# A change to a kernel

A Trainium2 kernel in Tile. Each change is traced through the code before it is run; then its result is given, and at the end why.

## The inputs

From the reference program:

~~~python
D_MODEL = 1024
BATCH = 1
SEQ = 256
DEPTH = 2
CHUNK = 64
SSD_HEAD_DIM = 64
SSD_WIDTH = D_MODEL // 2
SSD_HEADS = SSD_WIDTH // SSD_HEAD_DIM
SSD_GROUPS = 2
SSD_HPG = SSD_HEADS // SSD_GROUPS
SSD_STATE = 64
SSD_CONV = 4
SSD_XBC = SSD_WIDTH + 2 * SSD_GROUPS * SSD_STATE
RWKV_HEAD_DIM = 64
RWKV_WIDTH = D_MODEL // 4
RWKV_HEADS = RWKV_WIDTH // RWKV_HEAD_DIM
RWKV_DECAY_RANK = 32
RWKV_ICLR_RANK = 32
RWKV_GATE_RANK = 64
RWKV_SPLITS = [RWKV_WIDTH, RWKV_WIDTH, RWKV_WIDTH, RWKV_DECAY_RANK, RWKV_ICLR_RANK, RWKV_GATE_RANK]
RWKV_IN = sum(RWKV_SPLITS)
RWKV_GN_EPS = 64e-5
GLA_VALUE_DIM = 64
GLA_WIDTH = D_MODEL // 4
GLA_HEADS = GLA_WIDTH // GLA_VALUE_DIM
GLA_KEY_DIM = GLA_VALUE_DIM // 2
GLA_QK_WIDTH = GLA_HEADS * GLA_KEY_DIM
GLA_GATE_RANK = 16
GLA_GATE_TEMP = 16.0
MIX_WIDTH = SSD_WIDTH + RWKV_WIDTH + GLA_WIDTH
IN_SPLITS = [SSD_WIDTH, SSD_XBC, SSD_HEADS, RWKV_IN, GLA_QK_WIDTH, GLA_QK_WIDTH, GLA_WIDTH, GLA_WIDTH, GLA_GATE_RANK]
N_GROUPS = 4
~~~

The reference program's inputs, by name, type and shape:

~~~text
x: float32 [1, 256, 1024]
ln_in_g: float32 [1024]
ln_in_b: float32 [1024]
w_in: float32 [2, 1024, 2968]
ssd_conv_w: float32 [2, 4, 768]
ssd_conv_b: float32 [2, 768]
ssd_dt_bias: float32 [2, 8]
ssd_a_log: float32 [2, 8]
ssd_d: float32 [2, 8]
ssd_norm_g: float32 [2, 512]
rwkv_mu: float32 [2, 896]
rwkv_w0: float32 [2, 256]
rwkv_w2: float32 [2, 32, 256]
rwkv_a0: float32 [2, 256]
rwkv_a2: float32 [2, 32, 256]
rwkv_g2: float32 [2, 64, 256]
rwkv_k_k: float32 [2, 256]
rwkv_k_a: float32 [2, 256]
rwkv_r_k: float32 [2, 4, 64]
rwkv_ln_g: float32 [2, 256]
rwkv_ln_b: float32 [2, 256]
gla_w_a2: float32 [2, 16, 128]
gla_b_a: float32 [2, 128]
gla_norm_g: float32 [2, 256]
w_out: float32 [2, 1024, 1024]
ln1_g: float32 [2, 1024]
ln1_b: float32 [2, 1024]
moe_w_rg: float32 [2, 1024, 4]
moe_b_rg: float32 [2, 4]
moe_w_re: float32 [2, 1024, 32]
moe_b_re: float32 [2, 32]
moe_w_gate: float32 [2, 32, 1024, 512]
moe_w_up: float32 [2, 32, 1024, 512]
moe_w_down: float32 [2, 32, 512, 1024]
ln2_g: float32 [2, 1024]
ln2_b: float32 [2, 1024]
~~~

## The kernel

This version passes the check below. Parts that the changes do not touch are left out, as marked.

~~~python
import math
from contextlib import ExitStack, nullcontext
import concourse.bass as bass
import concourse.tile as tile
from concourse import mybir
from concourse.bass import ds
from concourse._compat import with_exitstack
F32 = mybir.dt.float32
F32R = mybir.dt.float32r
I32 = mybir.dt.int32
AF = mybir.ActivationFunctionType
OP = mybir.AluOpType
AX = mybir.AxisListType
# ... lines 14 to 24 stand in the diff
CAP_R = 2.5
KW = 0.7
# ... lines 27 to 35 stand in the diff
ZZ = "r"
COLS = dict(r=(1288, 256), v=(1800, 256), bc=(1024, 256), x0=(512, 256), x1=(768, 256), gg=(2696, 256), z0=(0, 256),
            z1=(256, 256), gk=(2312, 128), gv=(2440, 256))
# ... lines 39 to 45 stand in the diff
WE = 1
# ... lines 47 to 55 stand in the diff
SUBV = 2
SV = 4
QO = (1, 0, 0, 1)
ALPHA = math.sqrt(2.0)
CDEC = math.exp(-0.5)
PP = {}
_o = 0
for _n, _c in [("cw", 24), ("cb", 6), ("sng", 4), ("mu", 7), ("w0", 2), ("a0", 2), ("kk", 2),
               ("ka", 2), ("rk", 2), ("lng", 2), ("lnb", 2), ("ba", 1), ("gng", 2), ("D", 4),
               ("g1", 8), ("b1", 8), ("gx", 8), ("bx", 8)]:
# ... lines 66 to 70 left out
for _n, _c in [("ident", 128), ("eps", 6), ("sel", 8), ("ones", 128), ("strict", 128), ("blk", 128),
               ("iota", 64), ("big", 72), ("sel16", 8)]:
# ... lines 73 to 81 left out
def hybrid_trunk(ctx, tc, x, w_in, w_sm, pp, sw, rows, w_r, lnv, cst, w_out,
                 w_gate, w_up, w_down, out, dbg=None, stages=None):
    nc = tc.nc
    const = ctx.enter_context(tc.tile_pool(name="const", bufs=1))
    ring = ctx.enter_context(tc.tile_pool(name="ring", bufs=NR))
    hring = ctx.enter_context(tc.tile_pool(name="hring", bufs=NH))
    wk = ctx.enter_context(tc.tile_pool(name="wk", bufs=1))
    sm = ctx.enter_context(tc.tile_pool(name="sm", bufs=SMB))
    psp = ctx.enter_context(tc.tile_pool(name="psp", bufs=8, space=bass.MemoryType.PSUM))
    def shaped(t, shape):
# ... lines 92 to 97 left out
        elif len(shape) == 3:
            v = v.rearrange("p (a b c) -> p a b c", a=shape[0], b=shape[1])
        elif len(shape) == 4:
# ... lines 101 to 103 left out
    def ps(*shape, tag=None):
        t = tag or cur[0]
        t = "r" if t == "x" else t
        return shaped(psp.tile([128, 512], F32, tag="ps_" + t, name="ps", bufs=PB[t]), shape)
    def w512(*shape, name="w", tag=None):
        t = tag or cur[0]
        return shaped(wk.tile([128, 512], F32, tag="w_" + t, name=name, bufs=WB[t]), shape)
# ... lines 111 to 116 stand in the diff
        return sm.tile([128, n], dt, tag=name, name=name, bufs=bufs)
    mm = nc.tensor.matmul
    tabs = {AF.Tanh, AF.Silu, AF.Exp, AF.Ln}
    last_t = [None]
    def chain_t(i):
        if last_t[0] is not None:
            after(i, last_t[0])
        last_t[0] = i
    def act(out, in_, func, **kw):
        i = nc.scalar.activation(out, in_, func, **kw)
        if func in tabs:
            chain_t(i)
        return i
# ... lines 130 to 134 left out
    V = nc.vector
    G = nc.gpsimd
    class Line:
        def __init__(self, eng):
            self.eng, self.last = eng, None
# ... lines 140 to 143 left out
        def put(self, i):
            if self.last is not None:
                after(i, self.last)
            self.last = i
            return i
    Q = dict(P=Line(nc.tensor), A=Line(nc.scalar), V=Line(V), G=Line(G))
    flat = lambda a: a.rearrange("p a b -> p (a b)")
    def dump(name, ap):
        if dbg and name in dbg:
            nc.sync.dma_start(out=dbg[name], in_=ap)
    def dump_h(name, h):
        if dbg and name in dbg:
# ... lines 156 to 162 stand in the diff
    C = const.tile([128, NCC], F32, name="C")
    P = const.tile([128, L, NPP], F32, name="P")
    ROWS = const.tile([128, L, 52], F32, name="ROWS")
    nc.sync.dma_start(out=C[:, 0:NC0], in_=cst[:, 0:NC0])
    nc.sync.dma_start(out=P, in_=pp.rearrange("l p n -> p l n"))
    def constants(l, i, k):
# ... lines 169 to 171 left out
        elif i == 1:
# ... lines 173 to 175 left out
                nc.sync.dma_start(out=C[:, NC0:NCC], in_=cst[:, NC0:NCC])
        elif i == 2:
            for j in range(2):
                k[j] = w512(512, name="CM", tag="r")
                nc.sync.dma_start(out=k[j], in_=cst[:, NCC + 512 * j:NCC + 512 * (j + 1)])
# ... lines 181 to 186 stand in the diff
    ident = c("ident", 128)
    ones = c("ones", 128)
    strict = c("strict", 128)
    blk = c("blk", 128)
    eps_kk, eps_gn, eps_rms, eps_ln, one_c, mhalf = (c("eps", 1, i) for i in range(6))
    HS = [slice(0, 64), slice(64, 128)]
# ... lines 193 to 198 stand in the diff
    def stats(h, t, n):
        if t not in half:
            half[t] = small(2 * 6, "bst%d" % t).rearrange("p (c s) -> p c s", c=2), set()
        half[t][1].add(n)
        i = V.bn_stats(out=half[t][0][:, n, :], in_=h[t][n])
        if t and scaled[0] is not None:
            after(i, scaled[0])
    def norm_stats(h, t):
# ... lines 207 to 209 left out
        stv = half.pop(t)[0]
        mv = small(2, "bmv%d" % t)
        rs = small(3, "brs%d" % t)
        V.bn_aggr(out=mv, in_=flat(stv))
# ... lines 214 to 217 left out
    def normalize(h, dst, t, st=None):
# ... lines 219 to 224 left out
        act(dst[t][1], h[t][1], AF.Identity, scale=rstd, bias=nm)
    DP = const.tile([128, L, 41], F32, name="DP")
    def setup():
        G.tensor_copy(out=IDR.bitcast(F32R), in_=ident)
        for l in range(L):
# ... lines 230 to 232 left out
            for o, n, k in ((15, "D", 4), (19, "sng", 4), (23, "gng", 2)):
                G.tensor_scalar(DP[:, l, o:o + k], p_(l, n, 0, k), 0.5, None, op0=OP.mult)
            G.tensor_scalar(DP[:, l, 25:41], p_(l, "g1", 0, 16), ALPHA, None, op0=OP.mult)
            G.tensor_scalar(DP[:, l, 13:15], p_(l, "ka", 0, 2), -0.5, 1.0, op0=OP.mult, op1=OP.add)
    last_x = [None, None]
    rows_gb = []
    def transposed(src, h, g, b, between):
        pt = [ps(2, 256, tag="rrrs"[kq]) for kq in range(4)]
        st = [norm_stats(src, t) for t in range(2)]
        for t in range(2):
            normalize(src, h, t, st[t])
# ... lines 244 to 250 stand in the diff
                if kq % 2:
                    V.tensor_scalar(o[kq][:, a], pt[kq][:, a], g[:, k:k + 1], b[:, k:k + 1], op0=OP.mult, op1=OP.add)
                else:
                    act(o[kq][:, a], pt[kq][:, a], AF.Identity, scale=g[:, k:k + 1], bias=b[:, k:k + 1])
        def parts(kq):
            if kq % 2:
                last_x[kq // 2] = act(hi[kq].bitcast(F32R), o[kq], AF.Copy)
            else:
                V.tensor_copy(out=hi[kq].bitcast(F32R), in_=o[kq])
            (G if kq in XG else V).tensor_tensor(out=lo[kq].bitcast(F32R), in0=o[kq], in1=hi[kq], op=OP.subtract)
        for kq in (0, 2):
            evac(kq)
            evac(kq + 1)
            parts(kq)
            parts(kq + 1)
        between()
        return [(hi[k // 2][:, k % 2].bitcast(F32R), lo[k // 2][:, k % 2].bitcast(F32R), o[k // 2][:, k % 2]) for k in range(8)]
    def affine(h, gi):
        for n in range(2):
            for i, op in ((0, OP.mult), (1, OP.add)):
                r = w512(512, name="lnv", tag="d")
                nc.scalar.dma_start(out=r, in_=bass.AP(tensor=lnv.tensor, offset=lnv.offset + (gi + i) * D + n * 512,
                                                       ap=[[0, 128], [1, 512]]))
                for t in range(2):
# ... lines 275 to 288 stand in the diff
                mm(p, lhsT=ones[q:q + 1], rhs=r[q:q + 1])
# ... lines 290 to 296 stand in the diff
            (nc.scalar if QO[2 * t + n] else nc.sync).dma_start(out=out[0, t * 128:(t + 1) * 128, n * 512:(n + 1) * 512], in_=o[t][n])
        def shifted(t, n, eng):
            i = eng.scalar_tensor_tensor(o[t][n], o[t][n], st[t][1], rows[n][1], op0=OP.mult, op1=OP.add)
            store(t, n)
            return i
# ... lines 302 to 306 left out
        act(o[0][1], h[0][1], AF.Identity, scale=rstd, bias=nm)
        after(G.tensor_tensor(out=o[0][1], in0=o[0][1], in1=rows[1][0], op=OP.mult), powed[0])
# ... lines 309 to 315 left out
    def slot():
        return ring.tile([128, 2048], F32, tag="w", name="wslot")
    nsub = [0]
    last = [None]
    def split(w, eng=None):
        n = w.shape[1:]
        hi = shaped(hring.tile([128, 1024], F32, tag="wh", name="whi"), n)
        i = act(hi.bitcast(F32R), w, AF.Copy)
        if last[0] is not None:
            after(i, last[0])
        last[0] = i
        nsub[0] += 1
        if eng is None:
            eng = G if nsub[0] % SUBV == 0 and nsub[0] > SV else V
        lo = shaped(hring.tile([128, 1024], F32, tag="wh", name="wlo"), n)
        i = eng.tensor_tensor(out=lo.bitcast(F32R), in0=w, in1=hi, op=OP.subtract)
        if eng is V and normed[0] is not None:
            after(i, normed[0])
        return hi.bitcast(F32R), lo.bitcast(F32R)
    def mm3(out, lhs, rhs, start, stop):
        return (mm(out, lhsT=lhs[0], rhs=rhs[0], start=start, stop=False),
                mm(out, lhsT=lhs[0], rhs=rhs[1], start=False, stop=False),
                mm(out, lhsT=lhs[1], rhs=rhs[0], start=False, stop=stop))
    def load_in(l, c0, n):
        v = slot()[:, 0:8 * n]
        nc.sync.dma_start(out=v.rearrange("p (k c) -> p k c", k=8),
                          in_=w_in[l, :, c0:c0 + n].rearrange("(k p) c -> p k c", p=128))
# ... lines 343 to 354 stand in the diff
        if order[0]:
            if order[0] is not True:
                after(i, order[0])
# ... lines 358 to 381 stand in the diff
        def __init__(self, l):
            self.w, self.wp, self.k = {}, {}, {}
            nsub[0] = 0
            for i, (n, o, k) in enumerate([("lrq", 2056, 256), ("k", 1544, 256)] + [(n, *COLS[n]) for n in ORDER]):
                v, k = load_in(l, o, k)
                self.w[n] = v.rearrange("p (k c) -> p k c", k=8)
                constants(l, i, self.k)
            for i in OUTS:
                v = slot().rearrange("p (k c) -> p k c", k=2)
# ... lines 391 to 393 left out
        def ahead(self, n, eng=None):
            while self.order and len(self.wp) < n:
                n_, m = self.order.pop(0)
# ... lines 397 to 399 left out
        def parts(self, nm, m):
            while (nm, m) not in self.wp:
                self.ahead(len(self.wp) + 1)
            r = self.wp.pop((nm, m))
            self.ahead(NA)
            return r
    def mixer(l, h, xT, gi, W, WR):
        clock, blocked = [0.0], set()
        class Shared(dict):
            def __setitem__(self, k, v):
                dict.__setitem__(self, k, v)
                at[k] = clock[0] + DL
                blocked.clear()
        at = {}
        sh = Shared()
# ... lines 415 to 420 left out
        def proj(nm, nm_=2):
            p = ps(2, 256)
            for m in range(nm_):
                wp = W.parts(nm, m)
                if nm == FIRST and m == 0:
                    for j, (a, b) in enumerate(((0, 0), (1, 0), (0, 1))):
                        for k in range(8):
                            mm(p[:, m, :], lhsT=wp[a][:, k], rhs=xT[k][b], start=(j + k == 0), stop=(j + k == 9))
                    yield 2.6, 0, 1
                    continue
                for k in range(8):
                    mm3(p[:, m, :], [a[:, k] for a in wp], xT[k], k == 0, k == 7)
# ... lines 433 to 437 left out
        def shift(dst, p, i):
            act(dst, p, AF.Copy, scale=om(i))
            V.scalar_tensor_tensor(dst[:, 1:256], p[:, 0:255], mu(i), dst[:, 1:256], op0=OP.mult, op1=OP.add)
        q2 = lambda a: a.rearrange("p (q c) t -> p q (c t)", q=2)
        def rwkv():
# ... lines 443 to 453 left out
            act(qT, p[:, 1, :], AF.Copy, scale=32.0 ** -0.5)
            sh["qT"] = qT
            act(lr[0:32], lr[0:32], AF.Tanh)
            act(lr[64:128], lr[64:128], AF.Tanh, scale=0.5)
# ... lines 458 to 472 left out
            for q in range(2):
                act(q2(cw)[:, q], pw[:, q], AF.Tanh, scale=0.5, bias=DP[:, l, 7 + q:8 + q])
                act(ath[:, q], pa[:, q], AF.Tanh, scale=0.5, bias=DP[:, l, 9 + q:10 + q])
# ... lines 476 to 492 left out
            act(en, cs, AF.Exp, scale=-1.0)
            rn = w512(8, 64, name="rn")
            act(rn, pn, AF.Ln, bias=eps_kk)
            act(rn, rn, AF.Exp, scale=-0.5)
# ... lines 497 to 501 left out
            sh["B"] = True
# ... lines 503 to 515 left out
            lo, hi = ([slice(o, o + 32) for o in q] for q in ((0, 64), (32, 96)))
            TM, TA, XY = (w512(2, 8, 32, name=n) for n in ("TM", "TA", "XY"))
            Tm, TT, aT, aL = TM[:, 0], TM[:, 1], TA[:, 0], TA[:, 1]
            lev = lambda s: W.k[1][:, None, 32 * s:32 * s + 32].to_broadcast([128, 8, 32])
            cbs = [(c_, b) for c_ in range(4) for b in range(2)]
            blocks_ = [(q[a], w) for q in (lo, hi) for w in range(8) for a in range(2)]
            acopy = lambda out, in_: act(out, in_, AF.Copy)
            pb = ps(2, 8, 32)
            for q in range(2):
                for w, (c_, b) in enumerate(cbs):
                    for a, hs in enumerate(HS):
                        x, y = ar(hs, b, c_, 0)[:, 32 * q:32 * q + 32], bh[hs, 4 * b + c_]
                        if q == 0:
                            mm(pb[lo[a], 1, w], lhsT=x, rhs=y[:, 0:32])
                        else:
                            mm(pb[hi[a], :, w], lhsT=x, rhs=y.rearrange("p (e t) -> p e t", e=2))
# ... lines 532 to 535 left out
            for a in range(2):
                acopy(aL[hi[a]], pb[hi[a], 0])
# ... lines 538 to 549 left out
            bc4 = lambda v, hs: v[hs][:, None, :].to_broadcast([hs.stop - hs.start, 4, 64])
            ALL = slice(0, 128)
            def ends(x, pos):
                for b in range(2):
                    us = slice(4 * b, 4 * b + 4)
                    G.tensor_tensor(out=BK[b][:, :, (b + pos) % 2], in0=x[:, us],
                                    in1=ecw[:, us, 63:64].to_broadcast([128, 4, 64]), op=OP.mult)
            def side():
                p = ps(4, 128)
                for c_ in range(4):
                    nc.tensor.transpose(p[:, c_], flat(AR[c_ // 2][:, c_ % 2, 0]), ident)
# ... lines 561 to 564 left out
                rr = sh["rr"]
# ... lines 566 to 568 left out
                for a in range(2):
# ... lines 570 to 572 left out
                    for b, hs in enumerate(HS):
# ... lines 574 to 587 left out
                vv = sh["vv"]
# ... lines 589 to 601 left out
                for b in range(2):
                    p = ps(4, 2, 64)
                    for c_ in range(4):
                        nc.tensor.transpose(flat(p[:, c_]), flat(BK[b][:, c_]), ident)
# ... lines 606 to 619 left out
                sh["lg"], sh["bg"] = lg, gr
                yield 0.9, 2
                sh["side"] = True
            streams.append(["side", "r", side(), clock[0]])
            for s in range(1, 5):
                X = XY[:, s % 2]
# ... lines 626 to 628 left out
                V.tensor_tensor(out=X, in0=p, in1=lev(s), op=OP.mult)
                yield 1.25, 0.5
                p = ps(8, 32)
                for q, w in blocks_:
                    mm(p[q, w], lhsT=TT[q, w], rhs=X[q, w])
# ... lines 634 to 639 left out
            for q in range(2):
                act(tf[:, :, 32 * q:32 * q + 32], Tm, AF.Copy, scale=W.k[1][:, 192 + q:193 + q])
            Y = XY[:, 1]
            p = ps(8, 32)
            for w in range(8):
                for a in range(2):
                    mm(p[lo[a], w], lhsT=aL[hi[a], w], rhs=TT[hi[a], w])
            for a in range(2):
                (V.tensor_copy, acopy)[a](out=Y[lo[a]], in_=p[lo[a]])
            yield 0.7, 0.6
            p = ps(8, 32)
            for w in range(8):
                for a in range(2):
                    mm(p[hi[a], w], lhsT=Y[lo[a], w], rhs=Tm[lo[a], w])
            for a in range(2):
                (V.tensor_copy, acopy)[a](out=tf[hi[a], :, 0:32], in_=p[hi[a]])
            yield 0.7, 0.6
            p = ps(4, 2, 64)
            for c_ in range(4):
                nc.tensor.transpose(flat(p[:, c_]), flat(TF[:, c_]), ident)
# ... lines 660 to 664 left out
            for g in range(2):
                p = ps(2, 2, 2, 64)
                for i in range(2):
                    for b, hs in enumerate(HS):
# ... lines 669 to 672 left out
                for b, hs in enumerate(HS):
# ... lines 674 to 677 left out
            for b, hs in enumerate(HS):
# ... lines 679 to 682 left out
                us = slice(4 * b, 4 * b + 4)
# ... lines 684 to 688 left out
            for u in range(8):
                for a, hs in enumerate(HS):
# ... lines 691 to 706 left out
            py = ps(8, 64)
# ... lines 708 to 786 left out
        def prep():
            pt = ps(2, 8)
# ... lines 789 to 855 left out
        def ssd():
# ... lines 857 to 860 left out
            for g in range(2):
                gs = HS[g]
# ... lines 863 to 870 left out
            xs = [sh["x0"], sh["x1"]]
# ... lines 872 to 882 left out
            for i in range(4):
# ... lines 884 to 887 left out
                es = []
# ... lines 889 to 897 left out
                if i % 2 == 0:
                    py = ps(2, 256)
# ... lines 900 to 926 left out
        def linear():
# ... lines 928 to 931 left out
            for bg in range(3):
                t = w512(4, 128, name="KB") if bg == 0 else w512(2, 256, name="KB")
                n, nb, b0 = (128, 4, 0) if bg == 0 else (256, 2, 2 + 2 * bg)
                for i in range(nb):
                    V.tensor_scalar(t[:, i], cum[:, 1:1 + n], rb[:, b0 + i:b0 + i + 1], -60.0, op0=OP.subtract, op1=OP.max)
                act(t, t, AF.Exp, scale=-1.0)
                V.tensor_tensor(out=t, in0=t, in1=kT[:, None, 0:n].to_broadcast([128, nb, n]), op=OP.mult)
                KB += [t[:, i] for i in range(nb)]
            vg = sh["vg"]
            yield 0, 4
            st = [w512(4, 128, name="st") for hd in range(3)]
            for bg, (b0, j) in enumerate(((0, 0), (4, 0), (4, 1))):
# ... lines 944 to 947 left out
                for i in range(4):
                    o = mo + i * 32
                    V.tensor_tensor(out=st[bg][:, :, i * 32:i * 32 + 32], in0=p[:, i],
                                    in1=m384[:, None, o:o + 32].to_broadcast([128, 4, 32]), op=OP.mult)
# ... lines 952 to 954 left out
            for i in range(2):
                for j, (a, t, s0, s1) in enumerate(((0, 0, True, True), (128, 0, True, False), (128, 1, False, True))):
# ... lines 957 to 962 left out
            sh["yg"], sh["sq"] = yg, sq
            yield 1.7, 0
        def linear_out():
            yield from need("D", "sq")
            yg, sq = sh["yg"], sh["sq"]
# ... lines 968 to 970 left out
            act(rn, p, AF.Ln, scale=1.0 / 64, bias=eps_rms)
            act(rn, rn, AF.Exp, scale=-0.5)
            V.tensor_tensor(out=rn, in0=rn, in1=sh["gg"], op=OP.mult)
# ... lines 974 to 977 left out
            sh["o3"] = yg
        F = []
        def out_proj(a, n0):
            i = OUTS.index(n0)
            if i == PR:
                RT.extend(shifts(l, WR))
            if i == 2:
                F.extend([ps(512, tag=FT[2 * t + n]) for n in range(2)] for t in range(2))
            wp = [W.parts(n0, m) for m in range(2)]
            hi, lo = w512(2, 256, name="yh"), w512(2, 256, name="yl")
            act(hi.bitcast(F32R), a, AF.Copy)
            V.tensor_tensor(out=lo.bitcast(F32R), in0=a, in1=hi, op=OP.subtract)
            ap = [hi.bitcast(F32R), lo.bitcast(F32R)]
            for t in range(2):
                for n in range(2):
                    p = ps(512) if i < 2 else F[t][n]
                    for m in range(2):
# ... lines 995 to 997 left out
                        if i == 3 and t == 1:
                            if n + m:
                                after(j[0], Q["P"].last)
                            Q["P"].last = j[2]
                    if i == 0:
                        V.scalar_tensor_tensor(h[t][n], h[t][n], ALPHA, p, op0=OP.mult, op1=OP.add)
                    elif i == 1 or i == 3 and t == 0:
                        V.tensor_tensor(out=h[t][n], in0=p, in1=h[t][n], op=OP.add)
                    if i == 3 and t == 1 and n == 0:
                        V.tensor_tensor(out=h[1][0], in0=p, in1=h[1][0], op=OP.add)
                        RT.append([turn(h[0], n_) for n_ in range(2)])
                yield 2.6, 0
        def projections():
            yield from dense()
            for n0 in OUTS:
                yield from need("o%d" % n0)
                yield from out_proj(sh["o%d" % n0], n0)
        def attend():
# ... lines 1016 to 1023 left out
            elif GO == 1:
# ... lines 1025 to 1037 left out
        while streams:
            live = [q for q in streams if q[0] not in blocked]
            assert live, (sorted(blocked), list(sh), [(q[0], q[3]) for q in streams])
# ... lines 1041 to 1046 left out
            try:
                d = next(q[2])
# ... lines 1049 to 1052 left out
            if d is None:
# ... lines 1054 to 1061 left out
    def shifts(l, WR):
        g1, b1 = p_(l, "g1", 0, 8), p_(l, "b1", 0, 8)
        bw = w512(8, 36, name="bw", tag="s")
        G.tensor_tensor(out=bw, in0=WR, in1=b1[:, :, None].to_broadcast([128, 8, 36]), op=OP.mult)
        V.tensor_tensor(out=WR, in0=WR, in1=g1[:, :, None].to_broadcast([128, 8, 36]), op=OP.mult)
        su = small(72, "su").rearrange("p (i c) -> p i c", i=2)
        for i, v in enumerate((bw, WR)):
            V.tensor_reduce(out=su[:, i], in_=v.rearrange("p k c -> p c k"), axis=AX.X, op=OP.add)
        pw = ps(2, 36)
        mm(flat(pw), lhsT=ones, rhs=flat(su))
        V.tensor_tensor(out=su[:, 0], in0=pw[:, 0], in1=ROWS[:, l, 16:52], op=OP.add)
        V.tensor_copy(out=su[:, 1], in_=pw[:, 1])
        return [su]
    def turn(v, n):
        p = ps(4, 128, tag="sr"[n])
        for k in range(4):
            Q["P"].transpose(p[:, k], v[n][:, k * 128:(k + 1) * 128], ident)
# ... lines 1079 to 1081 left out
    def moe(l, src, part, early, WR, RT):
        pl = [ps(36, tag="r") for t in range(2)]
        g1, b1 = p_(l, "g1", 0, 8), p_(l, "b1", 0, 8)
        su, a0 = RT
        acc = [[ps(512, tag="s" if t * n else "d") for n in range(2)] for t in range(2)]
        PE, A, DV, GP = Q["P"], Q["A"], Q["V"], Q["G"]
        h, h1 = src, src[1]
        zh, zl = quarters("z", ZZ), quarters("z", ZZ)
# ... lines 1090 to 1106 left out
        def offset(t):
# ... lines 1108 to 1130 left out
        offset(0)
# ... lines 1132 to 1136 left out
        a1.append(turn(h1, 1))
        shift_(1)
        offset(1)
# ... lines 1140 to 1148 left out
        zp = [[[a.bitcast(F32R) for a in r] for r in z] for z in (zh, zl)]
        def residual(t, n):
            p = ps(4, 128, tag="r" if t * 2 + n < RS0 else "s")
            for k in range(4):
                if 2 * t + n < RS0:
                    PE.transpose(p[:, k], h[t][n][:, k * 128:(k + 1) * 128], ident)
                    continue
                for a in range(2):
                    mm(p[:, k], lhsT=zp[a][t][n][:, k * 128:(k + 1) * 128], rhs=IDR.bitcast(F32R), start=(a == 0), stop=(a == 1))
            e = w512(4, 128, name="res", tag="s")
            for k in range(4):
                (A if 2 * t + n < RS0 else nc.scalar).activation(e[:, k], p[:, k], AF.Identity, scale=DP[:, l, 25 + 4 * n + k:26 + 4 * n + k],
                    bias=DP[:, l, 33 + 4 * n + k:34 + 4 * n + k])
            yield
            for k in range(4):
                (PE.matmul if 2 * t + n < RS0 else mm)(acc[t][n][:, k * 128:(k + 1) * 128], lhsT=e[:, k], rhs=ident,
                                                       start=(k == 0 and 2 * t + n < RS0), stop=False)
        rr = [residual(*divmod(i, 2)) for i in range(RS0)]
        for v in rr:
            next(v)
        def first_max(v, u, n, off, nm):
# ... lines 1170 to 1173 left out
            V.tensor_tensor(out=top[:, :, 1:n + 1], in0=run, in1=run[:, :, n - 1:n].to_broadcast([128, u, n]), op=OP.is_equal)
            yield
            oh = small(u * n, nm + "o").rearrange("p (u n) -> p u n", u=u)
            V.tensor_tensor(out=oh, in0=top[:, :, 1:n + 1], in1=top[:, :, 0:n], op=OP.subtract)
            return run[:, :, n - 1], oh
        def group():
            gm, og = yield from first_max(lgG, 2, 4, 64, "g")
            ge = small(8, "ge").rearrange("p (t n) -> p t n", t=2)
            V.tensor_tensor(out=ge, in0=lgG, in1=gm[:, :, None].to_broadcast([128, 2, 4]), op=OP.subtract)
# ... lines 1183 to 1185 left out
            V.tensor_reduce(out=gw, in_=ge, axis=AX.X, op=OP.add)
# ... lines 1187 to 1190 left out
            V.tensor_tensor(out=gww, in0=og, in1=gw[:, :, None].to_broadcast([128, 2, 4]), op=OP.mult)
# ... lines 1192 to 1200 left out
        while any(r is None for r in res):
            for i in range(2):
                if res[i] is None:
                    try:
                        next(runs[i])
# ... lines 1206 to 1208 left out
        ou = og.rearrange("p t g -> p (t g)")[:, :, None].to_broadcast([128, 8, 8])
        SE = small(64, "SE").rearrange("p (u e) -> p u e", e=8)
        V.tensor_tensor(out=SE, in0=o1, in1=o2, op=OP.add)
        V.tensor_tensor(out=SE, in0=SE, in1=ou, op=OP.mult)
        SE = SE.rearrange("p u e -> p (u e)")
        pr = ps(64)
        if RS0:
            next(rr[0], None)
# ... lines 1217 to 1219 left out
        for v in rr[1:]:
            next(v, None)
        RM = small(64, "RM").rearrange("p (t n) -> p t n", t=2)
        V.scalar_tensor_tensor(RM.rearrange("p t n -> p (t n)"), pr, 1.0, SE, op0=OP.add, op1=OP.mult)
        def gates():
# ... lines 1225 to 1232 left out
            i = V.tensor_tensor(out=o1, in0=o1, in1=w1[:, :, None].to_broadcast([128, 8, 8]), op=OP.mult)
            after(i, oh_)
            V.tensor_tensor(out=o2, in0=o2, in1=q[:, :, None].to_broadcast([128, 8, 8]), op=OP.mult)
            GA = small(64, "GA").rearrange("p (u e) -> p u e", e=8)
            V.tensor_tensor(out=GA, in0=o1, in1=o2, op=OP.add)
            return GA.rearrange("p (t g) e -> p t (g e)", t=2)
        def most():
            pn = ps(32)
            mm(pn, lhsT=ones, rhs=SE[:, 0:32], start=True, stop=False)
            mm(pn, lhsT=ones, rhs=SE[:, 32:64], start=False, stop=True)
            cnt = small(1, "cnt")
            V.tensor_reduce(out=cnt, in_=pn, axis=AX.X, op=OP.max)
# ... lines 1245 to 1289 stand in the diff
                for i in range(2):
# ... lines 1291 to 1348 stand in the diff
                    yh, yl = w512(512, name="yy", tag="s"), w512(512, name="yy", tag="s")
                    act(yh.bitcast(F32R), py[n], AF.Copy, scale=gs)
                    V.scalar_tensor_tensor(yl.bitcast(F32R), py[n], gs, yh, op0=OP.mult, op1=OP.subtract)
# ... lines 1352 to 1386 stand in the diff
        with tc.If(v > CAP):
            ro = small(64, "ovr", bufs=1)
            go = small(64, "ovg", bufs=1)
            V.tensor_copy(out=ro, in_=RM.rearrange("p t n -> p (t n)"))
            V.tensor_copy(out=go, in_=GA.rearrange("p t n -> p (t n)"))
# ... lines 1392 to 1398 stand in the diff
                    rs_ = small(2, "srs")
                    V.tensor_scalar(rs_, rov[:, :, 0], float(-base), None, op0=OP.add)
                    for t in range(2):
                        V.tensor_scalar(oh[:, t], c("iota", 64), rs_[:, t:t + 1], None, op0=OP.is_equal)
                        V.tensor_scalar(gh[:, t], oh[:, t], gov[:, t, 0:1], None, op0=OP.mult)
                    pgt = ps(256)
                    for t in range(2):
                        nc.tensor.transpose(pgt[0:nb, t * 128:(t + 1) * 128], gh[:, t], ident)
                    gT = w512(256, name="sgT", tag="d")
                    V.tensor_copy(out=gT[0:nb], in_=pgt[0:nb])
                    p = ps(8, nb)
                    for k in range(8):
                        for t in range(2):
                            for a in range(2):
                                mm(p[:, k, :], lhsT=zp[a][t][k // 4][:, (k % 4) * 128:(k % 4 + 1) * 128].bitcast(F32),
                                   rhs=oh[:, t], start=(t + a == 0), stop=(t + a == 2))
                    xg = w512(8, nb, name="sxg", tag="d")
                    for k in range(8):
                        V.tensor_scalar(xg[:, k], p[:, k], p_(l, "g1", k), p_(l, "b1", k), op0=OP.mult, op1=OP.add)
                    res = []
                    for w in (w_gate, w_up):
                        p = ps(512)
                        for k in range(8):
                            wt = w512(512, name="swt", tag="r")
                            nc.sync.dma_start(out=wt, in_=w[l, ds(e, 1), k * 128:(k + 1) * 128, :].rearrange("o p f -> p (o f)"))
                            mm(p[0:nb], lhsT=xg[:, k, :], rhs=wt, start=(k == 0), stop=(k == 7))
                        res.append(p)
                    hh = w512(512, name="shh", tag="s")
                    act(hh[0:nb], res[0][0:nb], AF.Silu)
                    V.tensor_tensor(out=hh[0:nb], in0=res[1][0:nb], in1=hh[0:nb], op=OP.mult)
                    pt = ps(4, nb)
                    for j in range(4):
                        nc.tensor.transpose(pt[:, j, :], hh[0:nb, j * 128:(j + 1) * 128], ident[0:nb, 0:nb])
                    hT = w512(4, nb, name="shT", tag="s")
                    V.tensor_copy(out=hT, in_=pt)
                    for n in range(2):
                        py = ps(512)
                        for k in range(4):
                            wt = w512(512, name="swt", tag="r")
                            nc.sync.dma_start(out=wt, in_=w_down[l, ds(e, 1), k * 128:(k + 1) * 128, n * 512:(n + 1) * 512].rearrange("o p f -> p (o f)"))
                            mm(py[0:nb], lhsT=hT[:, k, :], rhs=wt, start=(k == 0), stop=(k == 3))
                        yy = w512(512, name="syy", tag="s")
                        V.tensor_copy(out=yy[0:nb], in_=py[0:nb])
                        for t in range(2):
                            po = ps(512)
                            mm(po, lhsT=gT[0:nb, t * 128:(t + 1) * 128], rhs=yy[0:nb])
# ... lines 1445 to 1453 left out
    src, h, gi, W = xin, xin, 0, Weights(0)
# ... lines 1455 to 1457 left out
    for l in range(L):
        xT = transposed(src, h, p_(l, "gx", 0, 8), p_(l, "bx", 0, 8), between)
        if l == 0:
            setup()
        last[0] = last_x[LX]
        WR = w512(8, 36, name="WR", tag="x")
        nc.sync.dma_start(out=WR, in_=w_r[l].rearrange("(k p) c -> p k c", p=128))
        F, part, RT = mixer(l, h, xT, gi, W, WR)
# ... lines 1466 to 1478 stand in the diff
    import numpy as np
    f = lambda n: np.ascontiguousarray(np.asarray(inp[n]))
    ch = lambda a: a.reshape(-1, 128).T
    a = {"x": f("x"), "w_in": f("w_in")}
    w_in = a["w_in"]
    a["w_sm"] = np.zeros((L, D, 32), np.float32)
# ... lines 1485 to 1487 left out
    for l in range(L):
        cols = []
        cwt = f("ssd_conv_w")[l]
        cols.append(cwt.T.reshape(6, 128, 4).transpose(1, 0, 2).reshape(128, 24))
        for n in ("ssd_conv_b", "ssd_norm_g", "rwkv_mu", "rwkv_w0", "rwkv_a0", "rwkv_k_k", "rwkv_k_a", "rwkv_r_k",
                  "rwkv_ln_g", "rwkv_ln_b", "gla_b_a", "gla_norm_g"):
            cols.append(ch(f(n)[l].reshape(-1)))
        cols.append(ch(np.repeat(f("ssd_d")[l], 64)))
        cols += [ch(f("ln1_g")[l]), ch(f("ln1_b")[l])]
        cols += [ch(f("ln_in_g")), ch(f("ln_in_b"))] if l == 0 else [ch(f("ln2_g")[l - 1]), ch(f("ln2_b")[l - 1])]
        pp.append(np.concatenate(cols, axis=1))
    a["pp"] = np.ascontiguousarray(np.stack(pp))
    a["sw"] = np.zeros((L, 128, 384), np.float32)
# ... lines 1501 to 1506 left out
    a["lnv"] = np.stack([f("ln_in_g"), f("ln_in_b")] + [f(n)[l] for l in range(L)
# ... lines 1508 to 1512 left out
    put("ident", i == j)
# ... lines 1514 to 1525 left out
    put("iota", 1 + t + 0 * s)
# ... lines 1527 to 1531 left out
    a["w_out"], a["w_gate"], a["w_up"], a["w_down"] = f("w_out"), f("moe_w_gate"), f("moe_w_up"), f("moe_w_down")
    return a
_ORDER = ["x", "w_in", "w_sm", "pp", "sw", "rows", "w_r", "lnv", "cst", "w_out", "w_gate", "w_up", "w_down"]
def kernel(**inputs):
# ... lines 1536 to 1541 left out
    args = [nc.dram_tensor(f"in_{n}_dram", arrays[n].shape, _mybir.dt.from_np(arrays[n].dtype),
                           kind="ExternalInput").ap() for n in _ORDER]
    out = nc.dram_tensor("out_0_dram", (1, T, D), F32, kind="ExternalOutput").ap()
# ... lines 1545 to 1548 left out
~~~

## The check

Each version is built for the chip and then run in the instruction-level simulator with its race detector on. The run must end, and the outputs must be finite and agree with the reference within bounds. A version can fail by a data race, a semaphore race, a deadlock, NaN or inf, wrong values, a read of memory that it has not written, or a refusal by the build. The simulator fills memory that was never written with NaN and refuses most reads of bytes that still belong to an earlier tile. Tile gives a tile its slot at its first write; tiles of one tag take their slots in the order in which the code first writes them, while other ready work may be reordered; a deadlock over slots is found when the kernel is built.

## Change 1, to the kernel above

~~~diff
--- before.py
+++ after.py
@@ -14,11 +14,13 @@
 L, T, D = 2, 256, 1024
 N_IN = 2968
 NE, FF = 32, 512
-CAP = 64
+CAP = 32
+QE = 4
 NR = 5
+NX = 3
 NH = 10
 PB = dict(r=3, d=3, s=2)
-WB = dict(x=13, r=27, d=9, s=7, sh=4)
+WB = dict(x=1, r=27, d=9, s=7, sh=4)
 PRI = ("r", "side", "s", "g", "d")
 LS = 2
 GO = 0
@@ -27,9 +29,9 @@
 DL = 4
 NA = 3
 GR = 2
-KINDS = ("xxxx", "xxxx", "rrrr", "rrrr", "rrrr", "rrrd", "ddds", "xxxx", "R", "R", "R", "R", "R", "H", "H", "H", "H", "H",
-         "dsss", "xxxx", "rrrr", "rrrr", "rrrr")
-ISSUE = ((8, 9, 0, 1, 10, 2, 3, 4, 11, 5, 13, 14, 12, 15, 16, 17, 6), (7, 20, 19, 21, 22))
+KINDS = ("R", "R", "X", "X", "R", "rrrr", "rrrr", "rrrr", "R", "rrrd", "H", "H", "R", "H", "H", "H", "ddds",
+         "X", "rrrr", "rrrr", "rrrr")
+ISSUE = 17
 HH = 2
 CN = 1
 ZT = "r"
@@ -39,7 +41,7 @@
 ORDER = ("r", "v", "bc", "x0", "x1", "gk", "gv", "gg", "z0", "z1")
 OUTS = (0, 1, 2, 3)
 RS0 = 2
-RES = 2
+RES = 1
 PR = 0
 XG = (0, 1, 2)
 LX = 1
@@ -47,9 +49,6 @@
 SP = 2
 FIRST = "lrq"
 FT = "ddds"
-Q2 = ("xxxx", "xxxx", "xxxx", "rrrr", "rrrr", "rrrr", "rrrr")
-QT = ("rrrr",) * 4
-TAIL = 9
 FRONT = 1
 SMB = 1
 LNEXP = "natural_log_exp_and_others"
@@ -111,6 +110,10 @@
     def w256(*shape, name="w", tag=None):
         t = (tag or cur[0]) + "h"
         return shaped(wk.tile([128, 264], F32, tag="w_" + t, name=name, bufs=WB[t]), shape)
+    def wide(name):
+        return ring.tile([128, 2048], F32, tag="xs", name=name, bufs=NX)
+    def quarters_of(v):
+        return [[v[:, (2 * t + n) * 512:(2 * t + n + 1) * 512] for n in range(2)] for t in range(2)]
     def quarters(name, tag=None):
         return [[w512(512, name=name, tag=tag) for n in range(2)] for t in range(2)]
     def small(n, name, bufs=None, dt=F32):
@@ -156,7 +159,7 @@
             for t in range(2):
                 for n in range(2):
                     nc.sync.dma_start(out=dbg[name][:, t, n * 512:(n + 1) * 512], in_=h[t][n])
-    xin = quarters("h")
+    xin = quarters_of(wide("h"))
     for t in range(2):
         for n in range(2):
             nc.sync.dma_start(out=xin[t][n], in_=x[0, t * 128:(t + 1) * 128, n * 512:(n + 1) * 512])
@@ -181,6 +184,10 @@
             if l == 0:
                 nc.sync.dma_start(out=ROWS, in_=bass.AP(tensor=rows.tensor, offset=rows.offset,
                                                         ap=[[0, 128], [52, L], [1, 52]]))
+                for ll in range(L):
+                    for v in range(2):
+                        nc.sync.dma_start(out=GB[:, ll, v].rearrange("p (i j) -> p i j", i=2), in_=bass.AP(
+                            tensor=lnv.tensor, offset=lnv.offset + (2 + 4 * ll + v) * D, ap=[[4, 128], [512, 2], [1, 4]]))
     def c(name, n=None, off=0):
         o = CC[name] + off
         return C[:, o:o + n]
@@ -193,6 +200,7 @@
     def p_(l, name, i=0, n=1):
         o = PP[name] + i
         return P[:, l, o:o + n]
+    GB = const.tile([128, L, 2, 8], F32, name="GB")
     SEL = const.tile([64, 8], F32, name="SEL")
     IDR = const.tile([128, 128], F32, name="IDR")
     half, scaled, normed, powed = {}, [None], [None], [None]
@@ -244,7 +252,9 @@
             for k in range(8):
                 nc.tensor.transpose(pt[k // 2][:, k % 2, t * 128:(t + 1) * 128],
                                     h[t][k // 4][:, (k % 4) * 128:(k % 4 + 1) * 128], ident)
-        o, hi, lo = ([w512(2, 256, name=n, tag=t) for kq in range(4)] for n, t in (("xT", "r"), ("xh", "x"), ("xl", "x")))
+        o = [w512(2, 256, name="xT", tag="r") for kq in range(4)]
+        hi, lo = ([v[:, kq * 512:(kq + 1) * 512].rearrange("p (a b) -> p a b", a=2) for kq in range(4)]
+                  for v in (wide("xh"), wide("xl")))
         def evac(kq):
             for a in range(2):
                 k = kq * 2 + a
@@ -275,14 +285,14 @@
                     G.tensor_tensor(out=h[t][n], in0=h[t][n], in1=r, op=op)
                 yield
     def bcast_rows():
-        r = w512(512, name="lnr", tag="x")
+        r = w512(512, name="lnr", tag="s")
         for n in range(2):
             for i in range(2):
                 q = 32 * (2 * n + i)
                 nc.gpsimd.dma_start(out=r[q:q + 1], in_=bass.AP(
                     tensor=lnv.tensor, offset=lnv.offset + (4 * L + i) * D + n * 512, ap=[[512, 1], [1, 512]]))
         for n in range(2):
-            rows_gb.append([w512(512, name="lnv", tag="x") for i in range(2)])
+            rows_gb.append([w512(512, name="lnv", tag="d") for i in range(2)])
             for i in range(2):
                 q = 32 * (2 * n + i)
                 p = ps(512, tag="r")
@@ -290,7 +300,7 @@
                 act(rows_gb[n][i], p, AF.Copy)
     def finish(h, rows):
         st = [norm_stats(h, t) for t in range(2)]
-        o = [[w512(512, name="h") for n in range(2)] for t in range(2)]
+        o = quarters_of(wide("h"))
         def scaled_(t, n):
             return V.scalar_tensor_tensor(o[t][n], h[t][n], st[t][0], rows[n][0], op0=OP.subtract, op1=OP.mult)
         def store(t, n):
@@ -343,12 +353,11 @@
         return v, n
     def blocks(l):
         r = []
-        for ep in range(NE // 2):
-            es = (2 * ep, 2 * ep + 1)
-            r.append([w[l, e, i * 512:(i + 1) * 512, :] for w in (w_gate, w_up) for i in range(2) for e in es])
-            r.append([w_down[l, e, i * 256:(i + 1) * 256, :] for i in range(2) for e in es])
-        r[-3], r[-2] = r[-2], r[-3]
-        return [b for g in r for b in g]
+        for q in range(NE // QE):
+            es = range(QE * q, QE * q + QE)
+            r += [w[l, e, i * 512:(i + 1) * 512, :] for w in (w_gate, w_up) for i in range(2) for e in es]
+            r += [w_down[l, e, i * 256:(i + 1) * 256, :] for i in range(2) for e in es]
+        return r
     order = [None]
     def fetch(out, in_):
         i = nc.sync.dma_start(out=out, in_=in_)
@@ -358,24 +367,22 @@
             order[0] = i
     def load_rows(src, kind):
         k, n = src.shape[0] // 128, src.shape[1]
-        src = src.rearrange("(k p) c -> p k c", p=128)
-        if kind == "R":
-            v = slot().rearrange("p (k c) -> p k c", k=k)
+        src = src.rearrange("(p k) c -> p (k c)", p=128)
+        if kind in "RX":
+            v = slot() if kind == "R" else wide("wwide")
             fetch(v, src)
-            v = v.rearrange("p k c -> p (k c)")
             return [v[:, j * 512:(j + 1) * 512] for j in range(4)]
         if kind == "H":
             r = []
             for i in range(2):
                 v = hring.tile([128, 1024], F32, tag="wh", name="whalf")
-                fetch(v.rearrange("p (k c) -> p k c", k=k // 2), src[:, i * k // 2:(i + 1) * k // 2])
+                fetch(v, src[:, i * 1024:(i + 1) * 1024])
                 r += [v[:, 0:512], v[:, 512:1024]]
             return r
         r = []
         for j in range(4):
             v = w512(512, name="wq", tag=kind[j])
-            a, b = divmod(j * 512, n)
-            fetch(v, src[:, a, b:b + 512])
+            fetch(v, src[:, j * 512:(j + 1) * 512])
             r.append(v)
         return r
     class Weights:
@@ -1245,45 +1252,40 @@
             cnti = small(1, "cnti", dt=I32)
             V.tensor_copy(out=cnti, in_=cnt)
             return cnti
-        iota = c("iota", 64)[:, None, :].to_broadcast([128, 4, 64])
+        iota = c("iota", CAP)[:, None, :].to_broadcast([128, 2 * QE, CAP])
         srcs = iter(blocks(l)[len(early):])
-        nb = 6 * NE - len(early)
-        kinds = []
-        rest = ["H"] * (NH // 2) + list(Q2)
-        tail = ((["H"] * (NH // 2) + list(QT)) * 2)[:TAIL - 2] if l + 1 < L else []
-        nb -= 2
-        while len(kinds) < nb - len(tail):
-            kinds += ["R"] * NR + rest
-        kinds = iter(kinds[:nb - len(tail)] + tail)
-        for i in ISSUE[1]:
+        nb = 6 * NE - len(early) - QE
+        tail = ["H"] * (NH // 2) if l + 1 < L else []
+        kinds = iter(((["R", "H"] * nb)[:nb - len(tail)]) + tail)
+        for i in range(ISSUE, len(early)):
             early[i] = load_rows(*early[i])
         order[0] = None
         def take():
-            b = early.pop(0) if early else (next(srcs), next(kinds))
-            return load_rows(*b) if type(b) is tuple else b
+            return early.pop(0) if early else load_rows(next(srcs), next(kinds))
         def load(n):
             r = []
             for w in range(n):
-                v = [take() for i in range(4)]
-                r.append([[v[j], v[2 + j]] for j in range(2)])
+                v = [take() for i in range(2 * QE)]
+                r.append([[v[j], v[QE + j]] for j in range(QE)])
             return r
         def load_last():
-            v = [load_rows(next(srcs), next(kinds)) for j in range(2)]
-            b = [next(srcs).rearrange("(k p) c -> p k c", p=128) for j in range(2)]
-            t = [[None] * 4 for j in range(2)]
+            v = [take() for j in range(QE)]
+            b = [next(srcs).rearrange("(p k) c -> p (k c)", p=128) for j in range(QE)]
+            t = [[None] * 4 for j in range(QE)]
             for q in (0, 2, 1, 3):
-                for j in range(2):
+                for j in range(QE):
                     t[j][q] = w512(512, name="wq", tag="r")
-                    nc.sync.dma_start(out=t[j][q], in_=b[j][:, q // 2, q % 2 * 512:q % 2 * 512 + 512])
-            return [[v[j], t[j]] for j in range(2)]
+                    nc.sync.dma_start(out=t[j][q], in_=b[j][:, q * 512:(q + 1) * 512])
+            return [[v[j], t[j]] for j in range(QE)]
         xg, ohf, GA, cnti, oh_ = [], None, None, None, None
-        def gather(ep):
+        ES = [slice(j * CAP, (j + 1) * CAP) for j in range(QE)]
+        def gather(q):
             nonlocal xg, ohf, oh_
-            ohf = w512(2, 4, 64, name="oh", tag="d")
+            ohf = w512(2, 2 * QE, CAP, name="oh", tag="d")
             oh = ohf.bitcast(F32R)
             for t in range(2):
                 oh_ = V.tensor_tensor(out=oh[:, t], in0=iota,
-                                in1=RM[:, t, 2 * ep:2 * ep + 4, None].to_broadcast([128, 4, 64]), op=OP.is_equal)
+                                in1=RM[:, t, QE * q:QE * q + 2 * QE, None].to_broadcast([128, 2 * QE, CAP]), op=OP.is_equal)
             xg = []
             for kq in range(4):
                 p = ps(2, 256, tag="rs"[kq % 2])
@@ -1291,58 +1293,59 @@
                     k = kq * 2 + i
                     for t in range(2):
                         for a in range(2):
-                            mm(p[:, i, :], lhsT=zp[a][t][k // 4][:, (k % 4) * 128:(k % 4 + 1) * 128],
+                            mm(p[:, i, :], lhsT=zp[a][t][k // 4][:, k % 4:512:4],
                                rhs=oh[:, t].rearrange("p a b -> p (a b)"), start=(t + a == 0), stop=(t + a == 2))
                 a = w512(2, 256, name="xg", tag="d")
                 for i in range(2):
                     k = kq * 2 + i
+                    g, b = GB[:, l, 0, k:k + 1], GB[:, l, 1, k:k + 1]
                     if kq % 2:
-                        act(a[:, i], p[:, i], AF.Identity, scale=g1[:, k:k + 1], bias=b1[:, k:k + 1])
+                        act(a[:, i], p[:, i], AF.Identity, scale=g, bias=b)
                     else:
-                        V.tensor_scalar(a[:, i], p[:, i], g1[:, k:k + 1], b1[:, k:k + 1], op0=OP.mult, op1=OP.add)
+                        V.tensor_scalar(a[:, i], p[:, i], g, b, op0=OP.mult, op1=OP.add)
                 xg.append(a)
-        def up(ep, Wg, Wu):
-            o = ep % 2 * 128
+        def up(q, Wg, Wu):
+            o = q % 2 * 128
             ohp = [ohf[:, t].rearrange("p a b -> p (a b)")[:, o:o + 128] for t in range(2)]
             pg, pu = ps(512), ps(512)
             for pp_, Wx in ((pg, Wg), (pu, Wu)):
                 for k in range(8):
-                    for j in range(2):
-                        mm(pp_[j * 64:j * 64 + 64], lhsT=xg[k // 2][:, k % 2, o + j * 64:o + j * 64 + 64],
+                    for j, es in enumerate(ES):
+                        mm(pp_[es], lhsT=xg[k // 2][:, k % 2, o + es.start:o + es.stop],
                            rhs=Wx[j][k // 4][k % 4], start=(k == 0), stop=(k == 7))
             hh = w512(512, name="hh", tag="s")
             act(hh, pg, AF.Silu)
             for i in range(HH):
                 w = slice(512 // HH * i, 512 // HH * (i + 1))
                 V.tensor_tensor(out=hh[:, w], in0=pu[:, w], in1=hh[:, w], op=OP.mult)
-            pgt = ps(258, tag="s")
+            pgt = ps(256 + QE, tag="s")
             for t in range(2):
                 nc.tensor.transpose(pgt[:, t * 128:(t + 1) * 128], ohp[t], ident)
             for t in range(2):
-                mm(pgt[:, 256:258], lhsT=ohp[t], rhs=GA[:, t, 2 * ep:2 * ep + 2], start=(t == 0), stop=(t == 1))
+                mm(pgt[:, 256:256 + QE], lhsT=ohp[t], rhs=GA[:, t, QE * q:QE * q + QE], start=(t == 0), stop=(t == 1))
             gT = w256(256, name="gT", tag="s")
             V.tensor_copy(out=gT.bitcast(F32R), in_=pgt[:, 0:256])
             gs = small(1, "gs", bufs=2)
-            V.tensor_copy(out=gs[0:64], in_=pgt[0:64, 256:257])
-            V.tensor_copy(out=gs[64:128], in_=pgt[64:128, 257:258])
+            for j, es in enumerate(ES):
+                V.tensor_copy(out=gs[es], in_=pgt[es, 256 + j:257 + j])
             pt = ps(4, 128)
             hT = w512(4, 128, name="hT", tag="s")
             for i in range(HH):
                 w = slice(4 // HH * i, 4 // HH * (i + 1))
                 for j in range(w.start, w.stop):
-                    nc.tensor.transpose(pt[:, j, :], hh[:, j * 128:(j + 1) * 128], ident)
+                    nc.tensor.transpose(pt[:, j, :], hh[:, j // 2 * 256 + j % 2:j // 2 * 256 + 256:2], ident)
                 act(hT[:, w], pt[:, w], AF.Copy)
             return hT, gT.bitcast(F32R), gs
-        def down(ep, Wd, hT, gT, gs):
-            last = ep == NE // 2 - 1
+        def down(q, Wd, hT, gT, gs):
+            last = q == NE // QE - 1
             py = [None, None]
             for i in range(2 if last else 1):
                 for n in range(2):
                     if i == 0:
                         py[n] = ps(512)
                     for k in (2 * i, 2 * i + 1) if last else range(4):
-                        for j in range(2):
-                            mm(py[n][j * 64:j * 64 + 64], lhsT=hT[:, k, j * 64:j * 64 + 64],
+                        for j, es in enumerate(ES):
+                            mm(py[n][es], lhsT=hT[:, k, es],
                                rhs=Wd[j][k // 2][k % 2 * 2 + n], start=(k == 0), stop=(k == 3))
                     if last and i == 0:
                         continue
@@ -1352,35 +1355,25 @@
                     for t in range(2):
                         for k, v in enumerate((yh, yl)):
                             mm(acc[t][n], lhsT=gT[:, t * 128:(t + 1) * 128], rhs=v.bitcast(F32R),
-                               start=(ep + k == 0 and 2 * t + n >= RS0), stop=(ep + k == NE // 2))
+                               start=(q + k == 0 and 2 * t + n >= RS0), stop=(q + k == NE // QE))
                         if last and n == 0:
                             stats(acc, t, n)
-        held = None
-        for ep in range(NE // 2):
-            if l == L - 1 and ep == NE // 2 - 2:
+        for q in range(NE // QE):
+            last = q == NE // QE - 1
+            W3 = load(2) + ([load_last()] if last else load(1))
+            if q % 2 == 0:
+                gather(q)
+            if l == L - 1 and last:
                 bcast_rows()
-            W2 = load(2)
-            if ep < NE // 2 - 2:
-                W2 += load(1)
-            elif ep == NE // 2 - 1:
-                held[1].extend(load(1))
-                W2.append(load_last())
-            if ep % 2 == 0:
-                gather(ep)
-            if ep == 0:
+            if q == 0:
                 GA = gates()
-            r = residual(*divmod(ep - RES + RS0, 2)) if 0 <= ep - RES < 4 - RS0 else iter(())
+            r = residual(*divmod(q - RES + RS0, 2)) if 0 <= q - RES < 4 - RS0 else iter(())
             next(r, None)
-            u = up(ep, *W2[:2])
+            u = up(q, *W3[:2])
             next(r, None)
-            if ep == CN:
+            if q == CN:
                 cnti = most()
-            if held:
-                down(ep - 1, held[1][2], *held[0])
-            if ep == NE // 2 - 2:
-                held = u, W2
-            else:
-                down(ep, W2[2], *u)
+            down(q, W3[2], *u)
         return acc, zp, RM, GA, cnti
     def overflow(l, zp, hs, RM, GA, cnti):
         v = nc.values_load(cnti[0:1, 0:1], min_val=0, max_val=T)
@@ -1392,7 +1385,7 @@
             rov = ro.rearrange("p (t n) -> p t n", t=2)
             gov = go.rearrange("p (t n) -> p t n", t=2)
             with tc.For_i(0, NE, 1) as e:
-                for base in (64, 128, 192):
+                for base in range(CAP, T, 64):
                     nb = 64
                     oh = w512(2, nb, name="soh", tag="d")
                     gh = w512(2, nb, name="sgh", tag="d")
@@ -1466,13 +1459,13 @@
         if stages == "mixer":
             break
         early, order[0] = list(zip(blocks(l), KINDS)), True
-        for i in ISSUE[0]:
+        for i in range(ISSUE):
             early[i] = load_rows(*early[i])
         acc, zp, RM, GA, cnti = moe(l, F, part, early, WR, RT)
         overflow(l, zp, acc, RM, GA, cnti)
         if l + 1 < L:
             W = Weights(l + 1)
-            src, h, gi = acc, quarters("h"), 4 + 4 * l
+            src, h, gi = acc, quarters_of(wide("h")), 4 + 4 * l
     if stages is None:
         finish(acc, rows_gb)
 def _layout(inp):
~~~

### Trace

1. The diff, hunk by hunk.
- `CAP` 64 to 32, `QE = 4`, `NX = 3`, `WB["x"]` 13 to 1.
- `KINDS` gets 21 entries with a new kind "X"; `ISSUE = 17`.
- `RES` 2 to 1; `Q2`, `QT`, `TAIL` removed.
- `wide()`: ring tag "xs", [128, 2048] fp32, 3 slots; `quarters_of`.
- `xin` becomes a wide tile.
- New DMAs fill `GB`, a const tile [128, L, 2, 8].
- `hi`, `lo` become two wide tiles.
- `bcast_rows`: `r` moves to tag "s", `rows_gb` to tag "d".
- `finish`: `o` is a wide tile.
- `blocks`: groups of 4 experts, 24 blocks each.
- `load_rows`: row layout "(p k)".
- `moe`: `iota`, kinds, loads, `gather`, `up`, `down` and the loop run over 8 quads.
- `overflow`: bases from `range(CAP, T, 64)`.
- Main loop: `ISSUE` as a count; the next `h` is wide.

2. SBUF space. Tag "x" falls from 13 × 2 KiB to 2 KiB, a saving of 24 KiB. Tag "xs" adds 3 × 8 KiB = 24 KiB. `GB` adds 2·2·8·4 = 128 bytes per partition. Net growth is 128 bytes; the total cannot be formed because the `small` tiles are partly left out.

3. Do the layouts agree? A gate block has 512 rows, k = 4; partition p holds rows 4p..4p+3, so quarter j is row 512·i + 4p + j. In `gather`, `zp[a][t][k // 4][:, k % 4:512:4]` puts feature 512·(k//4) + 4p + k%4 on partition p, matching `Wx[j][k // 4][k % 4]`. The `GB` pattern `[[4,128],[512,2],[1,4]]` gives element 4p + 512i + j at column 4i + j = k. `lnv` row 2 + 4·ll + v is taken as ln1_g, ln1_b: rows 0 and 1 are the input norm, and `gi = 4 + 4 * l` with `bcast_rows` at 4L mark the ln2 pair; the name list itself is left out.
A down block has 256 rows, partition p holds rows 2p, 2p+1; quarter index is 2·kk + n. The transpose for j = 0 reads `0:256:2`, j = 1 reads `1:256:2`, j = 3 reads `257:512:2`, each 128 columns: feature 256·(j//2) + 2p + j%2, matching `Wd[j][k // 2][k % 2 * 2 + n]`. All three index maps are consistent.

4. Legality of new operands. The strided `lhsT` has column step 4, within the range the Trainium skill (TensorE: Matmul & The Clock Gate) gives for weight loads. Outputs `pp_[es]` start at partitions 0, 32, 64, 96, the legal column tiles. Are interleaved groups safe in one bank? Each `start` clears bits only over its own 32-partition quadrant, and each expert owns one quadrant. `pgt` is 260 columns, under 512; its transposes finish in program order before the group at 256:260 opens, and cleared bits leave data intact. The `gs` copies use equal partitions on both sides. `GB` is written under `l == 0` in `constants`, traced by `Weights(0)` before any `gather`.

5. Block counts. 8 × 24 = 192 blocks. `early` holds 21, `nb` = 192 − 21 − 4 = 167, and `load_last` takes the final 4 straight from `srcs`. `stop=(q + k == NE // QE)` fires at q = 7, k = 1. `residual` runs at q = 1 (index 2) and q = 2 (index 3); `start` for those banks is at q = 0, k = 0, before them.

6. Slots of the first quad. Blocks 0–7 are gate, 8–15 up, 16–23 down.
- "R": blocks 0, 1, 4, 8, 12 = 5 = `NR`.
- "H": blocks 10, 11, 13, 14, 15 = 10 halves = `NH`.
- "X": blocks 2, 3, then 17. The three "xs" slots hold `h`, `xh`, `xl`. `xh` and `xl` free after the input projections, serving 2 and 3. `h` is read in `residual`; lines 1090–1148 that fix its last reader are left out, and block 17 is traced inside `moe`, needed only by `down(0)`.
- "d": block 9 takes 1, block 16 takes 3, `ohf` 1, `xg` 4: 9 = `WB["d"]`, exactly full.
- "r": 12 + 3 before `moe`, 8 for `zh`/`zl`, then 12 for blocks 18–20: 35 against 27. Blocks 5–7 free 12 during the gate matmuls of `up(0)`, whose weights were all traced earlier on the sync queue. That resolves it, provided `gather(0)` needs no "r" tile; its printed tiles are tag "d".
Blocks 21–23 are R, H, R and wait for `up(0)`, which does not depend on them.

7. A middle quad. Kinds alternate R, H and each block frees after one k-group. For gate half 0 the four blocks are 2 R + 2 H, all live at once; capacity is 5 R + 5 H. Blocks are consumed in groups of four in trace order. In `down` for q < 7 all 8 blocks are read in both n passes, so 8 are live: 4 R + 4 H, which fits. In the last quad of layer 0 the tail is 5 H (blocks 183–187): one up block and four down blocks, 10 halves, fitting exactly.

8. `bcast_rows` at q = 7 of the last layer. The last `gather` is q = 6: `ohf` plus 4 `xg` live through `up(7)`; `rows_gb` adds 4: 9 of 9 "d" slots, no wait. `r` on "s" is freed after its four matmuls. After `moe`, `ohf` and `xg` are released, so `overflow` has 5 "d" slots for `oh`, `gh`, `gT`, `xg`: 4 per base. `oh` and `gh` are dead before `xg` is consumed, so the next base proceeds. The DMA into `r` fills partitions 0, 32, 64, 96, the only ones the matmuls read.

9. Overflow now matters. 256 tokens × 2 choices over 32 experts average 16, so a count above 32 is possible. `iota` is 1-based: the main path covers ranks 1..32, bases 32, 96, 160, 224 cover 33..288 without gap or overlap. That body keeps the "(k p)" layout with `g1`, `b1` and contiguous `zp` slices, self-consistent. The loop body grows from 3 to 4 bases, code size only. The lines defining `e`-indexed views are partly left out.

10. Wide tiles across layers. After layer 0, `h` is a fresh wide tile, then `xh`, `xl`: 3 slots, all released by blocks 2, 3, 17. In `finish`, `o` finds a free slot. `WR` alone uses tag "x" among printed lines and is dead after `moe`; lines setting `cur[0]` are left out. `hi[kq]` written as float32r and `lo[kq]` occupy two different wide tiles, and Tile orders their accesses.

11. Weighing. Index maps, counts and PSUM groups all close. No certain fault appears. The main risk is a slot deadlock, since "d", "wh", "w" and "xs" are exactly full; the riskiest access is the block 17 load into "xs", closed by `ISSUE = 17`, which traces it inside `moe` after blocks 0–16. Second is the 128-byte SBUF growth or a refusal of the strided float32r `lhsT`. The forecast is a pass.

Verdict before the run: it passes the check (chance of passing: 62 in 100).

### Result

The version deadlocked.

~~~text
DeadlockException: Deadlock detected!
Tile soh_9231 (needed by I-9214, BassTileConditionalBlock from kernel.py::1380) is waiting for a slot of tag 'w_d' of pool 'wk' (bufs=9); only 4 of that tag's slots are held (by lnv_9040, lnv_9041, lnv_9048, lnv_9049), but this control-flow block can't start until as many are free as its body uses.
If the tiles on a line above must be live at the same time, raise bufs= for their tag or give some of them another tag.
  line 1538, in kernel: with _tile.TileContext(nc) as tc:
~~~

## Trying a fix

Step 8 counts the four `rows_gb` tiles to exactly 9 of 9 "d" slots and then leaves `overflow` 5, judged enough; those are the held lnv_9040, 9041, 9048 and 9049. The conditional block claims its body's slots before it starts, and `finish` frees these tiles only afterwards, so they need a tag the body never uses.

~~~diff
--- before.py
+++ after.py
@@ -287,4 +287,5 @@
     def bcast_rows():
         r = w512(512, name="lnr", tag="s")
+        rows_gb.extend(quarters_of(wide("lnv")))
         for n in range(2):
             for i in range(2):
@@ -293,5 +294,4 @@
                     tensor=lnv.tensor, offset=lnv.offset + (4 * L + i) * D + n * 512, ap=[[512, 1], [1, 512]]))
         for n in range(2):
-            rows_gb.append([w512(512, name="lnv", tag="d") for i in range(2)])
             for i in range(2):
                 q = 32 * (2 * n + i)
~~~

One "xs" tile now holds all four rows, and no printed line of the conditional body uses that tag, so its "d" claim meets nine free slots. By the last quad the layer's `h`, `xh`, `xl` and blocks 2, 3 and 17 are dead; `lnv` and the `o` of `finish` need two of three slots. No space is added. What remains is a fault the build stopped short of, in the run of the new quads or the `GB` layout. Chance of passing: 73 in 100.

The patched version passed the check.

The run confirms that the block can claim its slots once `rows_gb` leaves "d", and that the version with the quads, `GB` and four bases passes; it does not show whether a count exceeded `CAP`, and so whether the body with the four bases was executed. The patched version was not run on a chip. It cures the fault and replaces only the move of `rows_gb` to "d", at the price of an "xs" slot until `finish`. "they need a tag the body never uses" is too strong: the message also offers a larger `bufs=`. That `h` was dead by then rested partly on left-out lines.

## Why change 1 failed

The deciding rule comes from the message: a control-flow block cannot start until as many slots of a tag are free as its body uses. The demand is not printed; it exceeds 5 and is at most 9, since the patched version builds with the same body and `WB["d"]` = 9. Before the change the body took the same four "d" tiles per base, for three bases, but `rows_gb` sat on tag "x" and held no "d" slot across the block.

On a chip. The build stops while the instructions are being ordered, so no program exists and nothing reaches a chip.

The trace in hindsight. Step 8 reached the place and closed it wrongly: "`overflow` has 5 "d" slots for `oh`, `gh`, `gT`, `xg`: 4 per base", "so the next base proceeds." Its counts are right. It assumed without checking that `tc.If` asks for nothing at its entry and needs slots only tile by tile, as straight-line code does. The printed code showed a conditional block between `bcast_rows()` and `finish`, with four tiles newly held across it and 4 × 4 = 16 printed tiles of that tag in its body. Step 9 called the fourth base "code size only"; it does add four "d" tiles to the body, but the patched version keeps it and passes. Step 11 named a slot deadlock but picked block 17 on "xs".

Step 4 cited the column-step range as legality; the Trainium skill (TensorE: Matmul & The Clock Gate) gives it as a condition of fast weight load. The second risks, the 128 bytes of `GB` and the strided `lhsT`, both stand in the patched version.

To carry over. When a change moves a long-lived tile to another tag, lowers that tag's `bufs=` or adds tiles to a control-flow body, list each control-flow block between the tile's first write and last read and check whether the body allocates from that tag. Do not compare the slots free at the block's entry only with the tiles of one pass: here 5 were free, one base takes 4, and the block still could not start. The demand is not simply the count of tiles either, since a body with 16 builds on 9 slots; slots of the body's tags may be held across the block only if enough stay free for the body. Where that number is not known, hold none of them, or raise `bufs=` where space allows and build again.
